# A change to a kernel

A Trainium2 kernel in raw Bass. Each change is traced through the code before it is run; then its result is given, and at the end why.

## The inputs

From the reference program:

~~~python
D_MODEL = 1024
BATCH = 1
SEQ = 256
DEPTH = 2
N_A_LAYERS = DEPTH // 2
N_B_LAYERS = DEPTH - N_A_LAYERS
HEAD_DIM = 64
A_HEADS = D_MODEL // (2 * HEAD_DIM)
A_VDIM = 2 * HEAD_DIM
A_QK_WIDTH = A_HEADS * 2 * HEAD_DIM
A_V_WIDTH = A_HEADS * A_VDIM
B_HEADS = D_MODEL // HEAD_DIM
B_WIDTH = B_HEADS * HEAD_DIM
FFN_HIDDEN = 256 * ((8 * D_MODEL // 3 + 255) // 256)
BLOCK_Q = 128
NUM_BUCKETS = 32
MAX_DISTANCE = 128
N_MOD = 9
EPS = 1e-6
DEPTH_2 = 1
N_MEM = 256
SC_WIDTH = D_MODEL
SC_KERNEL = 3
CF_WIDTH = D_MODEL
CF_KERNEL = 31
XA_HEADS = 4
XA_HEAD_DIM = D_MODEL // XA_HEADS
PEER_HEADS = 8
PEER_NKEYS = 128
PEER_TOPK = 16
PEER_QDIM = 256
PEER_HALF = PEER_QDIM // 2
PEER_EXPERTS = PEER_NKEYS * PEER_NKEYS
PEER_CHUNK = 128
IN_COLS = 3 * SC_WIDTH + 2 * CF_WIDTH + 2 * D_MODEL
_drawn_inputs = setup_inputs
def setup_inputs(seed=0):
    out = dict(first_inputs(seed))
    for name, value in second_inputs(seed + 1).items():
        if name != "x":
            out[name + "_2"] = value
    return out
def setup_inputs(seed=0):
    import zlib
    import numpy as np
    out = dict(_drawn_inputs(seed))
    spreads = {}
    factors = {'norm_g': 3.036,
     'a_lambda': 4.542,
     'a_subln_g': 3.97,
     'kv_ada_b': 3.365,
     'kv_norm_g': 4.913,
     'cf_b_pw1_2': 4.069,
     'cf_conv_b_2': 2.688,
     'cf_ln_g_2': 3.91,
     'cf_ln_b_2': 4.441,
     'cf_b_pw2_2': 3.095,
     'norm_xa_g_2': 8.0,
     'norm_mem_g_2': 7.204,
     'final_norm_g_2': 8.036,
     'norm_peer_g_2': 8.0,
     'peer_u_2': 2.673}
    for name, (base, spread) in spreads.items():
        noise = np.random.default_rng([zlib.crc32(name.encode()), seed]).standard_normal(out[name].shape)
        drawn = base * np.exp(spread * noise) if base else spread * noise
        out[name] = __import__('jax').numpy.asarray(drawn.astype(out[name].dtype))
    for name, factor in factors.items():
        out[name] = (out[name] * factor).astype(out[name].dtype)
    return out
~~~

## The kernel

This version passes the check below. Parts that the changes do not touch are left out, as marked.

~~~python
import math
from contextlib import ExitStack
import numpy as np
import concourse.bass as bass
from concourse import mybir
F32 = mybir.dt.float32
F32R = mybir.dt.float32r
U32 = mybir.dt.uint32
ACT = mybir.ActivationFunctionType
ALU = mybir.AluOpType
AX = mybir.AxisListType
P = 128
D = 1024
DC = D // P
SEQ = 256
TT = SEQ // P
# ... lines 17 to 46 left out
N_MEM, N_FINAL, N_MIX, N_XA, N_PEER = 7, 8, 9, 10, 11
# ... lines 48 to 51 left out
TILE = DC * 2 * P
# ... lines 53 to 70 left out
LIN = {}
# ... lines 72 to 95 left out
        ln.tile0, ln.chunk0, ln.unit0 = len(TILE_UNIT), len(FREE), unit
# ... lines 97 to 112 left out
        ln.unit_end, ln.freed_a, ln.freed_d = unit, counts["a"], counts["d"]
        LIN[name] = ln
# ... lines 115 to 121 left out
STEP0 = {"A": 0, "B": 8, "X": 16}
STEP_END = {"A": 8, "B": 16, "X": 18}
TAPS_IN_A, TAPS_IN_G, TAPS_IN_K, TAPS_IN_V, TAPS_IN_B = 13, 9, 9, 9, 3
RAW_TILES = 2
WIDE = SEQ + 2
RSET = {n: 8 * k for k, n in enumerate([2, 3, 6, N_XA, N_PEER])}
SHIFTED = (2, 3, 6)
# ... lines 129 to 142 left out
COEFS = [(n, n + BATCH) for n in range(0, N_ROWS - BATCH, BATCH)]
# ... lines 144 to 169 left out
def build_program(nc, a, out):
    ctx = ExitStack()
    with ctx:
# ... lines 173 to 177 left out
        KF = 1024
# ... lines 179 to 185 left out
        WORK_AT = X_AT + 2 * KF
# ... lines 187 to 203 left out
        row_pair = [place(f"row_pair{k}", at_, 2 * D) for k, at_ in enumerate(row_areas)]
# ... lines 205 to 209 left out
        XTOK = three(place("XTOK", SQ_AT, TT * D), TT)
# ... lines 211 to 217 left out
        VS = three(place("VS", VS_AT, TT * D), TT)
        EL = three(place("EL", VS_AT, DC * SEQ, F32R), DC)
        SUBR = three(place("SUBR", VS_AT, DC * SEQ), DC)
        HTOK = three(place("HTOK", VS_AT, TT * D), TT)
        X = three(place("X", X_AT, DC * SEQ), DC)
# ... lines 223 to 227 left out
        RAWS = {2: (EHX, ELX), 3: (EHX, ELX), 6: (EHX, ELX), N_XA: (HHX, HLX), N_PEER: (HHX, HLX)}
        first = place("first", WORK_AT + 6 * KF, 4 * TILE)
# ... lines 230 to 242 left out
        root = rinv = root_one[:, 0:SEQ]
# ... lines 244 to 280 left out
        QT = wk(0, 2048, DC, SEQ)
        KT = wk(2048, 2048, DC, SEQ)
        V = wk(4096, 2048, TT, D)
# ... lines 284 to 315 left out
        VX = three(place("VX", MOD_AT + TILE, TT * D), TT)
        gfin = mr(D)
# ... lines 318 to 334 left out
        RT = mr(TT)
        assert at_mr[0] <= 2 * TILE
        ps = ctx.enter_context(nc.psum_tensor("ps", [P, 8, 512], F32))
        ps_norm = ps[:, 4, 0:SEQ]
        ps_token = ps[:, 4, 0:TT]
        ps_direct = ps[:, 6, 0:4]
        ps_s = (ps[:, 5:7, :], ps[:, 2:5:2, :])
        ps_x = [ps[:, b, :].rearrange("p (a n) -> p a n", a=2) for b in (5, 6)]
# ... lines 343 to 351 left out
        def row_u(n):
            return row_pair[n % ROW_SLOTS][:, 0:D]
        def row_v(n):
            return row_pair[n % ROW_SLOTS][:, D:2 * D]
# ... lines 356 to 358 left out
        def first_tile(n):
            if n < 4:
                return first[:, n * TILE:(n + 1) * TILE]
# ... lines 362 to 414 left out
        freed = {"a": sem("freed_by_scalar"), "d": sem("freed_by_vector")}
        scores_done = sem("scores_done")
        logits_ready = sem("logits_ready")
        exp_ready = sem("exp_ready")
# ... lines 419 to 472 left out
        def _(sp):
# ... lines 474 to 512 left out
            for name in ("x_k0", "mix_a", "mix_g", "x_k1", "x_v", "mix_b", "sc_out", "cf_out", "mix_out", "x_q", "x_o"):
# ... lines 514 to 516 left out
            for t in range(TT):
# ... lines 518 to 521 left out
            for t in range(TT):
# ... lines 523 to 525 left out
            sp.wait_ge(out_written, 32 * TT)
        @block.gpsimd
        def _(pool):
# ... lines 529 to 537 left out
            def split(g, i=None):
                if g < N_TILES and LOW[g][0] == "p":
                    pool.wait_ge(hi_ready, at(i, BODY, g + 1))
                    nc.gpsimd.tensor_tensor(slot(w_lo, g), slot(raw, g), f32(slot(w_hi, g)), ALU.subtract
                                            ).then_inc(low["p"], 1)
# ... lines 543 to 605 left out
            presums(N_XA)
# ... lines 607 to 610 left out
            def gather(n):
# ... lines 612 to 621 left out
                if n == 14:
                    pool.wait_ge(sub_scores, TT * PH)
# ... lines 624 to 633 left out
        def _(pe):
            mm, turn = nc.tensor.matmul, nc.tensor.transpose
            def freed_wait(q, i):
                if i is None:
                    if BEFORE[q] is not None:
                        e, n = FREE[BEFORE[q]]
                        pe.wait_ge(freed[e], n)
                    return
                e, n = FREE[q - BANKS + 2 * BODY]
                pe.wait_ge(freed[e], i * BODY + (n - BODY))
            def product(out_, whole, split, k0, k1, first, last, left=False):
                for k in range(k0, k1):
                    for n, (u, v_) in enumerate(((0, 0), (0, 1), (1, 0))):
                        ops = (whole(u, k), split(v_, k))
                        ins = mm(out_, ops[1] if left else ops[0], ops[0] if left else ops[1],
                                 start=(first and k == k0 and n == 0), stop=(last and k == k1 - 1 and n == 2))
# ... lines 650 to 655 left out
            def feat_tile(name, t, i=None, mid=None, new=None, raw=False):
                ln = LIN[name]
                g = ln.tile0 + t
                tile_wait(g, i)
                w = wparts(g)
                second = name in ("x_k0", "x_k1", "sc_out", "mix_out", "x_q", "x_o")
                src = (EH, EL) if second else [p_[:, :, 0:SEQ] for p_ in RAWS[N_PEER]] if name == "pq" else (HH, HL)
                if new is not None and t == (RAW_TILES if raw else 0):
                    hi_sem, lo_sem, n0 = (eh_ready, el_ready, ESET[new]) if second else (hh_ready, hl_ready, SET[new])
                    for part in range(2):
                        for m in range(2):
                            q = ln.chunk0 + 2 * t + m
                            if part == 0:
                                freed_wait(q, i)
                            for k in range(DC):
                                if m == 0:
                                    pe.wait_ge((hi_sem, lo_sem)[part], n0 + k + 1)
                                for u in range(2 - part):
                                    last = mm(ps[:, BANK[q], 0:SEQ], w[u][:, k, m * P:(m + 1) * P], src[part][:, k, :],
                                              start=(part == 0 and k == 0 and u == 0), stop=(part == 1 and k == DC - 1))
                            if part == 1:
                                last.then_inc(units_done, 1)
                    return
                for m in range(2):
                    q = ln.chunk0 + 2 * t + m
                    freed_wait(q, i)
                    if m == 1 and mid is not None:
                        mid()
                    o = ps[:, BANK[q], 0:SEQ]
                    wk_ = lambda u, k: w[u][:, k, m * P:(m + 1) * P]
                    xk_ = lambda u, k: src[u][:, k, :]
                    last = product(o, wk_, xk_, 0, DC, True, True)
                    last.then_inc(units_done, 1)
            def raw_tile(name, t, n, mid=None):
# ... lines 690 to 698 left out
                for k in range(DC):
                    if t == 0:
                        pe.wait_ge(raw_hi, RSET[n] + k + 1)
                    for m in range(2):
                        for u in range(2):
                            mm(outs[m], w[u][:, k, m * P:(m + 1) * P], hi[:, k, 0:wide], start=(k == 0 and u == 0), stop=False)
                    if t == 0:
                        pe.wait_ge(raw_lo, RSET[n] + k + 1)
                    for m in range(2):
                        last = mm(outs[m], w[0][:, k, m * P:(m + 1) * P], lo[:, k, 0:wide], start=False, stop=(k == DC - 1))
# ... lines 709 to 712 left out
            def tok_tile(name, t, mid=None):
# ... lines 714 to 718 left out
                for m in range(TT):
                    q = ln.chunk0 + TT * t + m
# ... lines 721 to 726 left out
            def norm_sum(n, ks=range(DC)):
                for k in ks:
# ... lines 729 to 733 left out
                    last = mm(ps_norm, ones[:, :], SQ[:, k, :], start=(k == 0), stop=(k == DC - 1))
                    if k == DC - 1:
                        last.then_inc(sumsq_ready, 1)
            def ffn(f, w_in, w_out, new, nxt, ada, raw_n=None):
# ... lines 738 to 740 left out
                t0 = RAW_TILES if raw else 0
# ... lines 742 to 744 left out
                pe.wait_ge(freed["a"], FREE[ln.chunk0][1] - 1)
                pe.wait_ge(freed["d"], FREE[ln.chunk0 + 1][1] - 1)
                with pe.Fori(0, 3) as i:
                    for t in range(t0, t0 + BODY):
                        feat_tile(w_in, t, i=i, new=new, raw=raw)
                for t in range(18 + t0, 22):
                    feat_tile(w_in, t, mid=(lambda: norm_sum(N_MEM)) if not more and t == 21 else None)
# ... lines 752 to 759 left out
                    if m == 0:
                        pe.wait_ge(hidden_lo, 2 + FC * f + WO_K * (half + 1))
                    w = wparts(g)
                    product(ps[:, BANK[q], 0:SEQ], lambda u, k: w[u][:, k - WO_K * half, :],
                            lambda u, k: (GUH, GUL)[u][:, k, :], WO_K * half, WO_K * (half + 1), half == 0, half == 1
                            ).then_inc(units_done, 1)
                if more and nxt not in RSET:
                    norm_sum(nxt)
            def residual(name, new, nxt):
                for t in range(4):
                    feat_tile(name, t, new=new)
            def attention(kind):
                s0, s1 = STEP0[kind], STEP_END[kind]
# ... lines 773 to 797 stand in the diff
                                r = slice(64 * m, 64 * m + 64)
                                for n, (q_, k_) in enumerate(((QTH, KH), (QTL, KH), (QTH, KL))):
                                    last = mm(o, q_[r, c, qt * P:(qt + 1) * P], k_[r, c, 0:nk], start=(n == 0), stop=(n == 2))
                        last.then_inc(scores_done, 1)
                def squares_sum(b):
                    pe.wait_ge(sub_sq, b + 1)
                    if b == 2:
                        pe.wait_ge(sub_root, 1)
                    mm(ps[:, SUB_BANK[b], :], ones[:, :], SQ[:, 2 * b:2 * b + 2, :], start=True, stop=True
                       ).then_inc(sub_sum, 1)
                def turn_probs(s):
                    pe.wait_ge(probs_ready, 2 * s + 2)
                    if s:
                        pe.wait_ge(probsT_ready, s)
                    for m in range(1 if kind == "A" else 2):
                        bank = PT_BANK[m]
                        blocks = [(0, 0), (0, 1), (1, 1)] if kind != "X" else [(0, 0), (0, 1), (1, 0), (1, 1)]
                        for b, (k, qt) in enumerate(blocks):
                            last = turn(ps[:, bank, b * P:(b + 1) * P], PR[:, qt, m, k * P:(k + 1) * P], ident[:, :])
                    last.then_inc(turned, 1)
                def values(s):
                    c = s - s0
                    pe.wait_ge(probsT_ready, s + 1)
                    if s:
                        pe.wait_ge(attn_ready, s)
                    if kind == "X":
                        for m in range(2):
                            for e in range(2):
                                f = (2 * c + m) * hw + e * P
                                for k in range(2):
                                    last = mm(ps[:, m, e * SEQ:(e + 1) * SEQ], v[:, k, f:f + P],
                                              PT[s % 2][:, m, k * SEQ:(k + 1) * SEQ], start=(k == 0), stop=(k == 1))
                    else:
                        for m in range(1 if kind == "A" else 2):
                            f = c * P + m * hw
                            rows = slice(m * hw, m * hw + hw)
                            mm(ps[rows, 0, 0:SEQ], v[:, 0, f:f + hw], PT[s % 2][:, m, 0:SEQ], start=True, stop=False)
                            last = mm(ps[rows, 0, P:SEQ], v[:, 1, f:f + hw], PT[s % 2][:, m, SEQ:SEQ + P],
# ... lines 836 to 842 stand in the diff
                    if s + 2 < s1:
                        scores(s + 2)
                    if kind == "A" and s - s0 in (3, 5, 7):
                        squares_sum((s - s0 - 3) // 2)
                    turn_probs(s)
                    if s > s0:
                        values(s - 1)
                values(s1 - 1)
                if kind == "A":
                    squares_sum(3)
            pe.wait_ge(vec_consts, 1)
            pe.wait_ge(consts_ready, 3)
            pe.wait_ge(small_loaded, 64)
            mm(ps[0:A_HEADS, OUT_BANKS[0], :], table[:, :], onehot, start=True, stop=True).then_inc(units_done, 8)
# ... lines 857 to 860 left out
            for m in range(4):
                for k in range(DC):
                    w = mod_ring[:, (k // 4) * TILE:(k // 4 + 1) * TILE].rearrange("p (k n) -> p k n", k=4)
                    last = mm(ps_direct[:, m:m + 1], w[:, k % 4, m * P:(m + 1) * P], c_act[:, k:k + 1],
# ... lines 865 to 867 left out
            for t in range(4):
                feat_tile("a_q", t, new="n1")
            for t in range(4):
                feat_tile("a_k", t)
            for t in range(4):
                tok_tile("a_v", t)
            pe.wait_ge(freed["a"], LIN["a_v"].freed_a)
            pe.wait_ge(freed["d"], LIN["a_v"].freed_d)
            attention("A")
            pe.wait_ge(attn_ready, STEP_END["A"])
# ... lines 878 to 882 left out
            for t in range(2, 4):
                feat_tile("s_k", t, new="n3", raw=True)
# ... lines 885 to 892 left out
            for m in range(TT):
                freed_wait(ln.chunk0 + 6 + m, None)
            for k in range(DC):
                for m in range(TT):
# ... lines 897 to 903 left out
            for t in range(4):
                feat_tile("b_q", t, new="n5")
            pe.wait_ge(freed["d"], LIN["b_q"].freed_d)
# ... lines 907 to 911 left out
            feat_tile("x_k0", 0, mid=lambda: norm_sum(N_FINAL))
            feat_tile("x_k0", 1, mid=lambda: norm_sum(N_MIX))
            for t in range(16):
                feat_tile("mix_a", t, new="n8")
            for t in range(8):
                feat_tile("mix_g", t)
            for t in range(2):
                feat_tile("x_k1", t)
            for t in range(4):
                tok_tile("x_v", t)
            for t in range(4):
                feat_tile("mix_b", t)
            for t in range(4):
                feat_tile("sc_out", t, new="c3")
                if t == 0:
                    for k in range(DC):
                        pe.wait_ge(conv_done, k + 1)
                        last = mm(ps_norm, ones[:, :], Z[:, k, :], start=(k == 0), stop=(k == DC - 1))
                    last.then_inc(mean_sum, 1)
                if t == 1:
                    for k in range(DC):
                        pe.wait_ge(ln_sq, k + 1)
                        last = mm(ps_norm, ones[:, :], SQ[:, k, :], start=(k == 0), stop=(k == DC - 1))
                    last.then_inc(ln_sum, 1)
            for t in range(4):
                feat_tile("cf_out", t, new="cf")
            residual("mix_out", "merged", N_XA)
            raw_tile("x_q", 0, N_XA, mid=lambda: norm_sum(N_XA))
# ... lines 940 to 953 stand in the diff
            residual("x_o", "attX", N_PEER)
            def head_scores(h):
                e, n = FREE[LIN["pq"].chunk0 + 2 * h + 1]
                pe.wait_ge(freed[e], n)
                for t in range(TT):
                    if h == 0:
                        pe.wait_ge(token_root, 1)
                    if 0 < h < 3:
                        pe.wait_ge(tok_ready, 2 * (h - 1) + t + 1)
                    elif h:
                        pe.wait_ge(s_ready, 2 * (h - 1) + t + 1)
                    if h == 0 and t == 0:
                        pe.wait_ge(sub_loaded, 16)
                    for p_ in range(2):
                        last = mm(ps[:, SUBKEY_BANK[t], p_ * NK:(p_ + 1) * NK], QP[:, 2 * h + p_, t * P:(t + 1) * P],
# ... lines 969 to 978 left out
            def token_sums():
# ... lines 980 to 982 left out
                for t in range(TT):
                    for k in ks:
                        last = mm(ps_token[:, t:t + 1], SQ[:, k, t * P:(t + 1) * P], ones[:, 0:1],
# ... lines 986 to 988 left out
            for t in range(1, 8):
                feat_tile("pq", t, mid=lambda: head_scores(t - 1))
                if t <= TT:
# ... lines 992 to 994 left out
            pe.wait_ge(freed["a"], LIN["pq"].freed_a)
            for t in range(TT):
                for c in range(2):
                    last = mm(ps[:, 2 * t + c, :], ident[:, :], XTOK[:, t, c * 512:(c + 1) * 512], start=True, stop=False)
                last.then_inc(x_summed, 1)
            for t in range(TT):
                with pe.Fori(0, ROUNDS) as i:
                    for d in range(DIAGS):
                        k = d // len(MATRIX_ROWS) * BATCH + MATRIX_ROWS[d % len(MATRIX_ROWS)]
                        pe.wait_ge(diag_ready, i * DIAGS + (t * ROUNDS * DIAGS + d + 1))
                        for c in range(2):
                            last = mm(ps[:, 2 * t + c, :], diag[:, d, :], row_v(k)[:, c * 512:(c + 1) * 512],
# ... lines 1007 to 1009 left out
                for c in range(2):
                    last = mm(ps[:, 2 * t + c, 0:P], mask[:, 0:P], mask[:, 0:P], start=False, stop=True)
                last.then_inc(sums_done, 1)
        @block.scalar
        def _(act):
            step = Chain(act, act_step)
            f = nc.scalar.activation
            def split(g, i=None):
                if g >= N_TILES:
                    return
                act.wait_ge(w_loaded[g % RING], at(i, 16 * BODY // RING, 16 * (g // RING + 1)))
                if g >= RING:
                    act.wait_ge(units_done, at(i, 2 * BODY, TILE_UNIT[g - RING]))
                f(slot(w_hi, g), slot(raw, g), ACT.Copy).then_inc(hi_ready, 1)
# ... lines 1024 to 1030 left out
            def square(n, k, ready=None):
                if ready is not None:
                    act.wait_ge(freed["d"], ready)
# ... lines 1034 to 1039 left out
            def raw_high(n, k, ready):
                g = NORMS[n][0]
                act.wait_ge(freed["d"], ready)
                f(RAWS[n][0][:, k, 0:SEQ], X[:, k, :], ACT.Copy,
                  scale=gain[:, k:k + 1] if n in SHIFTED else prm[:, g + k:g + k + 1]).then_inc(raw_hi, 1)
# ... lines 1045 to 1059 left out
            def norm_root(n):
                act.wait_ge(sumsq_ready, RANK[n] + 1)
                f(root[:, :], ps_norm, ACT.Sqrt, scale=1.0 / D, bias=eps[:, :]).then_inc(root_ready, 1)
# ... lines 1063 to 1078 left out
            def take(name, q, dst, func=ACT.Copy, **kw):
                q = LIN[name].chunk0 + q
                act.wait_ge(units_done, CHUNK_UNIT[q])
                assert FREE[q][0] == "a"
                f(dst, ps[:, BANK[q], 0:SEQ], func, **kw).then_inc(freed["a"], 1)
            def bias_part(k):
# ... lines 1085 to 1089 left out
                elif k % 2 == 0:
# ... lines 1091 to 1097 left out
            def ffn(n, w_in, w_out, nxt, ada, raw_n=None):
# ... lines 1099 to 1101 left out
                t0 = RAW_TILES if raw else 0
                def slot_(t, i=None):
# ... lines 1104 to 1108 left out
                    act.wait_ge(freed["d"], at(i, BODY, FREE[q + 1][1] - 2))
                    f(silu[:, t % 2, :], ps[:, BANK[q], 0:SEQ], ACT.Silu).then_inc(freed["a"], 1)
                    act.wait_ge(freed["d"], at(i, BODY, FREE[q + 1][1]))
# ... lines 1112 to 1114 left out
                if raw:
                    split(ln.tile0 + 3)
                    split(ln.tile0 + 4)
                    for t in range(RAW_TILES):
                        q = ln.chunk0 + 2 * t
                        act.wait_ge(raw_scaled, 2 * (n // 2) + t + 1)
                        act.wait_ge(freed["d"], FREE[q + 1][1] - 2)
                        f(silu[:, t % 2, :], TX[:, 2 * t, 0:SEQ], ACT.Silu, bias=TX[:, 2 * t, SEQ:SEQ + 1]).then_inc(freed["a"], 1)
                        act.wait_ge(freed["d"], FREE[q + 1][1])
# ... lines 1124 to 1164 left out
            def exps(s):
                par = s % 2
                kind = STEPS[s][0]
                for qt in range(TT):
                    act.wait_ge(logits_ready, 2 * s + qt + 1)
                    if s >= 2:
                        act.wait_ge(probs_ready, 2 * s + qt - 3)
                    nk = SEQ if kind == "X" or qt == 1 else P
                    for m in range(2):
                        b = 2 * qt + m
                        src, sign = (ps_x[qt][:, m, 0:nk], 1.0) if kind == "X" else (LG[:, qt, m, 0:nk], -1.0)
                        last = f(EX[par][:, qt, m, 0:nk], src, ACT.Exp, bias=nmax[:, par, b:b + 1], scale=sign,
                                 accum_out=rowsum[:, par, b:b + 1])
                    last.then_inc(exp_ready, 1)
            def sub_sqrt(b):
                act.wait_ge(sub_sum, b + 1)
                f(SUBR[:, 2 * b:2 * b + 2, :].rearrange("p a n -> p (a n)"), ps[:, SUB_BANK[b], :], ACT.Sqrt, scale=1.0 / P,
# ... lines 1182 to 1185 left out
            def attention(kind):
                s0, s1 = STEP0[kind], STEP_END[kind]
                def output(s):
                    c = s - s0
# ... lines 1190 to 1195 left out
                    if kind != "A" or c % 2:
# ... lines 1197 to 1200 left out
                    elif kind == "B":
                        f(HH[:, c, :], OT[:, c, :], ACT.Copy).then_inc(hh_ready, 1)
                    elif c % 2:
                        f(SQ[:, c - 1:c + 1, :], OT[:, c - 1:c + 1, :], ACT.Square).then_inc(sub_sq, 1)
                def turned_copy(s):
# ... lines 1206 to 1209 left out
                    for m in range(1 if kind == "A" else 2):
# ... lines 1211 to 1214 left out
                exps(s0)
                for s in range(s0, s1):
                    if s + 1 < s1:
                        exps(s + 1)
                    turned_copy(s)
                    if kind == "A" and s - s0 in (3, 5, 7):
                        sub_sqrt((s - s0 - 3) // 2)
                    if s > s0:
                        output(s - 1)
                    if kind == "A" and s - s0 == 6:
                        sub_high(0)
                        sub_high(1)
                    if kind == "A" and s - s0 == 7:
                        sub_high(2)
                output(s1 - 1)
# ... lines 1230 to 1244 left out
            act.sem_inc(freed["a"], 6)
# ... lines 1246 to 1260 left out
            for t in range(4):
# ... lines 1262 to 1264 left out
                for m in range(2):
                    q = 2 * t + m
                    take("a_q", q, QT[:, q, :], scale=HD ** -0.5)
# ... lines 1268 to 1270 left out
            for t in range(4):
# ... lines 1272 to 1274 left out
                take("a_v", 2 * t, V[:, 0, t * 256:(t + 1) * 256])
            attention("A")
# ... lines 1277 to 1291 left out
            for t in range(4):
# ... lines 1293 to 1295 left out
                take("s_v", 2 * t, VS[:, 0, t * 256:(t + 1) * 256])
# ... lines 1297 to 1299 left out
            step(f(f_t, f_t, ACT.Exp, scale=-1.0))
# ... lines 1301 to 1304 left out
            for t in range(4):
# ... lines 1306 to 1308 left out
                for q in (2 * t, 2 * t + 1):
                    qq = LIN["b_q"].chunk0 + q
                    act.wait_ge(units_done, CHUNK_UNIT[qq])
                    f(QTH[:, q, :], ps[:, BANK[qq], 0:SEQ], ACT.Copy, scale=HD ** -0.5).then_inc(qh_ready, 1)
# ... lines 1313 to 1327 left out
            def begin_taps(c):
                act.wait_ge(freed["d"], FREE[LIN["mix_a"].chunk0 + 4 * c + 3][1])
                f(C3[:, c, :], U[:, c, 0:SEQ], ACT.Copy, scale=col("sc_w", c))
                f(Z[:, c, :], CV[:, c, 0:SEQ], ACT.Identity, scale=col("cf_w", c), bias=col("cf_conv_b", c))
                f(SQ[:, c, :], CV[:, c, 1:1 + SEQ], ACT.Copy, scale=col("cf_w", 8 + c)).then_inc(first_taps, 1)
            for c in range(DC):
# ... lines 1334 to 1336 left out
                if c >= 2:
                    act.wait_ge(freed["d"], FREE[LIN["mix_a"].chunk0 + 4 * (c - 2) + 3][1])
                take("mix_a", 4 * c, T0[:, c % 2, :])
                split(LIN["mix_a"].tile0 + 2 * c + 3)
                take("mix_a", 4 * c + 2, T1[:, c % 2, :], ACT.Sigmoid, bias=col("cf_b_pw1", 8 + c))
            for t in range(8):
# ... lines 1343 to 1345 left out
                for q in (2 * t, 2 * t + 1):
                    take("mix_g", q, SG[:, q, :] if q < DC else CG[:, q - DC, :], ACT.Sigmoid)
            for t in range(2):
                split(LIN["x_k1"].tile0 + t + 2)
                for q in (2 * t, 2 * t + 1):
                    take("x_k1", q, KTX[:, 4 + q, :])
            for t in range(4):
                split(LIN["x_v"].tile0 + t + 2)
                for m in range(TT):
                    take("x_v", 2 * t + m, VX[:, m, t * 256:(t + 1) * 256])
            def short_high(k):
                act.wait_ge(freed["d"], FREE[LIN["mix_b"].chunk0 + k][1])
# ... lines 1358 to 1369 left out
            f(ZB, ps_norm, ACT.Copy, scale=1.0 / D).then_inc(mean_ready, 1)
# ... lines 1371 to 1375 left out
            f(root[:, :], ps_norm, ACT.Sqrt, scale=1.0 / D, bias=eps[:, :]).then_inc(ln_root, 1)
            act.wait_ge(units_done, LIN["mix_b"].unit_end)
            for k in range(DC):
                act.wait_ge(ln_scaled, k // 4 + 1)
                f(Z[:, k, :], Z[:, k, :], ACT.Silu, scale=col("ln_g", k), bias=col("ln_b", k)).then_inc(ln_ready, 1)
# ... lines 1381 to 1386 left out
            def merged_high(k):
                act.wait_ge(freed["d"], FREE[LIN["cf_out"].chunk0 + k][1])
                f(EH[:, k, :], SG[:, k, :], ACT.Copy).then_inc(eh_ready, 1)
            for t in range(4):
                split(LIN["cf_out"].tile0 + t + 2)
                if t:
                    merged_high(2 * t - 2)
                    merged_high(2 * t - 1)
            merged_high(6)
            merged_high(7)
            residual("mix_out", N_XA)
            split(LIN["x_q"].tile0 + 2)
            norm_root(N_XA)
            norm_high(N_XA, second=True)
            turned_copy, output = attention("X")
            s0, s1 = STEP0["X"], STEP0["X"] + 1
# ... lines 1403 to 1416 stand in the diff
            split(LIN["pq"].tile0 + 2)
            act.wait_ge(sumsq_ready, RANK[N_PEER] + 1)
            f(RT, ps_token, ACT.Sqrt, scale=1.0 / D, bias=eps[:, :]).then_inc(token_root, 1)
            def sub_copies(h):
                for t in range(TT):
                    act.wait_ge(sub_scores, 2 * h + t + 1)
                    f(S[t][:, 2 * h:2 * h + 2, :].rearrange("p a n -> p (a n)"), ps[:, SUBKEY_BANK[t], 0:2 * NK],
                      ACT.Copy, scale=RT[:, t:t + 1]).then_inc(s_ready, 1)
            def tok_copies(j):
                for half in range(2):
                    act.wait_ge(tok_turned, 2 * j + half + 1)
                    f(XTOK[:, j, half * 512:(half + 1) * 512], ps[:, SUBKEY_BANK[half], :], ACT.Copy).then_inc(tok_ready, 1)
            for t in range(8):
# ... lines 1430 to 1434 left out
                take("pq", 2 * t, QP[:, 2 * t, :])
                take("pq", 2 * t + 1, QP[:, 2 * t + 1, :])
                if 0 < t <= TT:
# ... lines 1438 to 1443 left out
            def diagonals(first, last):
                for n in range(first, last):
# ... lines 1446 to 1450 left out
                    f(diag[:, (used - 1) % DIAGS, :], ident[:, :], ACT.Copy, scale=CF[:, n:n + 1]).then_inc(diag_ready, 1)
            def length(t):
# ... lines 1453 to 1455 left out
                f(YS[:, t:t + 1], YS[:, t:t + 1], ACT.Sqrt, scale=1.0 / D, bias=eps[:, :]).then_inc(yroot_ready, 1)
            for g in range(AHEAD):
                gates_exp(g)
            for j, (first, last) in enumerate(COEFS):
                act.wait_ge(dots_done, last)
                f(DOT[:, first:last], DOT[:, first:last], ACT.Gelu).then_inc(gelu_ready, 1)
                act.wait_ge(cf_ready, j + 1)
                diagonals(first, last)
# ... lines 1464 to 1470 left out
        def _(dve):
            step = Chain(dve, dve_step)
            v = nc.vector
            def split(g, i=None):
                if g < N_TILES and LOW[g][0] == "v":
                    dve.wait_ge(hi_ready, at(i, BODY, g + 1))
                    v.tensor_tensor(slot(w_lo, g), slot(raw, g), f32(slot(w_hi, g)), ALU.subtract
                                    ).then_inc(low["v"], 1)
# ... lines 1479 to 1502 left out
            def norm(n, src, name=None, mods_done=None, dst=None, lows=True, rooted=None):
                g, m0 = NORMS[n]
                dst = T if dst is None else dst
                if m0 is not None and n not in SHIFTED:
                    dve.wait_ge(mods_ready, summed((mods_done - 1) // 2))
                    step(v.scalar_tensor_tensor(gain[:, :], mods[:, m0 + 8:m0 + 16], 1.0, prm[:, g:g + 8],
                                                ALU.add, ALU.mult))
                if n in RANK and n > 0:
                    dve.wait_ge(root_ready, RANK[n] + 1)
                    step(v.reciprocal(rinv[:, :], root[:, :]))
                if rooted is not None:
                    rooted()
                def low(k):
                    dve.wait_ge(hh_ready, SET[name] + k + 1)
                    v.scalar_tensor_tensor(HL[:, k, :], T[:, k, :], mods[:, m0 + k:m0 + k + 1], f32(HH[:, k, :]),
                                           ALU.add, ALU.subtract).then_inc(hl_ready, 1)
                for k in range(DC):
                    gk = prm[:, g + k:g + k + 1] if m0 is None else gain[:, k:k + 1]
                    v.scalar_tensor_tensor(dst[:, k, :], src[:, k, :], gk, rinv[:, :], ALU.mult, ALU.mult
                                           ).then_inc(t_ready, 1)
                if m0 is not None and lows:
                    for k in range(DC):
                        low(k)
                return low
# ... lines 1527 to 1546 left out
            def take(name, q, op):
                q = LIN[name].chunk0 + q
                dve.wait_ge(units_done, CHUNK_UNIT[q])
                assert FREE[q][0] == "d"
                op(ps[:, BANK[q], 0:SEQ]).then_inc(freed["d"], 1)
            def ffn(n, w_in, w_out, gate0, nxt, ada, raw_n=None, begin=None):
# ... lines 1553 to 1555 left out
                t0 = RAW_TILES if raw else 0
                def slot_(t, i=None):
# ... lines 1558 to 1566 left out
                    dve.wait_ge(freed["a"], at(i, BODY, FREE[q - 1][1]))
                    dve.wait_ge(hidden_lo, at(i, BODY, FC * n + t + 1))
                    v.tensor_tensor(graw[:, t % 2, :], ps[:, BANK[q], 0:SEQ], silu[:, t % 2, :], ALU.mult
                                    ).then_inc(freed["d"], 1)
                if raw:
                    split(ln.tile0 + 3)
                    dve.wait_ge(hl_ready, SET[{2: "n2", 6: "n6"}[raw_n]] + DC)
                    for t in range(RAW_TILES):
# ... lines 1575 to 1577 left out
                    for t in range(RAW_TILES):
                        q = ln.chunk0 + 2 * t
                        dve.wait_ge(raw_scaled, 2 * (n // 2) + t + 1)
                        dve.wait_ge(freed["a"], FREE[q][1])
                        dve.wait_ge(hidden_lo, FC * n + t + 1)
                        v.scalar_tensor_tensor(graw[:, t % 2, :], TX[:, 2 * t + 1, 0:SEQ], TX[:, 2 * t + 1, SEQ:SEQ + 1], silu[:, t % 2, :],
                                               ALU.add, ALU.mult).then_inc(freed["d"], 1)
# ... lines 1585 to 1594 left out
                for m in range(DC):
# ... lines 1596 to 1603 left out
                    if not more and m == 1:
                        norm(N_MEM, MEM, dst=MEM)
# ... lines 1606 to 1611 left out
                    take(w_out, m, lambda p: v.scalar_tensor_tensor(
# ... lines 1613 to 1618 left out
            def residual(name, nxt, gate0=None):
                for t in range(4):
# ... lines 1621 to 1624 left out
                    for q in (2 * t, 2 * t + 1):
                        if gate0 is None:
                            take(name, q, lambda p: v.tensor_tensor(X[:, q, :], p, X[:, q, :], ALU.add))
                        else:
                            take(name, q, lambda p: v.scalar_tensor_tensor(
# ... lines 1630 to 1632 left out
            def logits(s):
# ... lines 1634 to 1641 left out
                for qt in range(TT):
                    u = 2 * s + qt
                    dve.wait_ge(scores_done, u + 1)
                    if s:
                        dve.wait_ge(exp_ready, u - 1)
                    if kind == "X":
                        v.reduce_max(nmax[:, par, 2 * qt:2 * qt + 2], ps_x[qt], axis=AX.X, negate=True
                                     ).then_inc(logits_ready, 1)
                        continue
                    nk = SEQ if qt == 1 else P
                    for m in range(2):
                        if kind == "A":
                            b = bias[:, c, SEQ - nk:SEQ]
                        else:
                            b = decay[:, 2 * c + m, :] if qt else decay0[:, m, :]
                        last = v.tensor_tensor_reduce(out=LG[:, qt, m, 0:nk], in0=ps_s[qt][:, m, 0:nk], in1=b,
                                                      scale=-1.0, scalar=3.0e38, op0=ALU.add, op1=ALU.min,
                                                      accum_out=nmax[:, par, 2 * qt + m:2 * qt + m + 1])
                    last.then_inc(logits_ready, 1)
            def probs(s):
                kind, c = STEPS[s]
                par = s % 2
                dve.wait_ge(exp_ready, 2 * s + 2)
                r = rscale[:, par, :]
                step(v.reciprocal(r, rowsum[:, par, :]))
                if kind == "A":
# ... lines 1668 to 1670 left out
                if kind == "A":
                    for qt, nk in ((0, P), (1, SEQ)):
                        step(v.tensor_scalar(PR[:, qt, 0, 0:nk], EX[par][:, qt, 0, 0:nk], r[:, 2 * qt:2 * qt + 1], None,
                                             ALU.mult), lag=1)
                    for qt, nk in ((0, P), (1, SEQ)):
                        if qt:
                            dve.wait_ge(dve_step, step.n)
                        v.scalar_tensor_tensor(PR[:, qt, 0, 0:nk], EX[par][:, qt, 1, 0:nk], r[:, 2 * qt + 1:2 * qt + 2],
                                               PR[:, qt, 0, 0:nk], ALU.mult, ALU.add).then_inc(probs_ready, 1)
                    return
                for qt in range(TT):
                    nk = SEQ if kind == "X" or qt == 1 else P
                    v.tensor_tensor(PR[:, qt, :, 0:nk], EX[par][:, qt, :, 0:nk],
                                    r[:, 2 * qt:2 * qt + 2].unsqueeze(2).broadcast_to([P, 2, nk]), ALU.mult
# ... lines 1685 to 1693 left out
            def attention(kind):
                s0, s1 = STEP0[kind], STEP_END[kind]
                logits(s0)
                for s in range(s0, s1):
                    if s + 1 < s1:
                        logits(s + 1)
                    if kind == "B" and s - s0 + 3 < DC:
                        key_low(s - s0 + 3)
                    probs(s)
                    if kind == "A" and s - s0 >= 4:
                        sub_norm(s - s0 - 4)
# ... lines 1705 to 1710 left out
            dve.sem_inc(freed["d"], 2)
# ... lines 1712 to 1723 left out
            step(v.reciprocal(rinv[:, :], root[:, :]))
# ... lines 1725 to 1729 left out
            norm(0, X, "n0", 8)
# ... lines 1731 to 1736 left out
            norm(1, X, "n1", 24)
# ... lines 1738 to 1743 left out
            for t in range(4):
# ... lines 1745 to 1748 left out
                for q in (2 * t, 2 * t + 1):
                    take("a_k", q, lambda p: v.tensor_copy(KT[:, q, :], p))
            for t in range(4):
# ... lines 1752 to 1754 left out
                take("a_v", 2 * t + 1, lambda p: v.tensor_copy(V[:, 1, t * 256:(t + 1) * 256], p))
            dve.wait_ge(bias_loaded, 16)
            attention("A")
# ... lines 1758 to 1762 left out
            norm(2, X, "n2", 36)
            ffn(1, "f01_in", "f01_out", MOD_L0 + 64, 3, 36, raw_n=2, begin=lambda: raw_begin(3, 44))
            split(LIN["s_k"].tile0 + 2)
            norm(3, X, "n3", 44)
            split(LIN["s_k"].tile0 + 3)
            mod_take(27)
            for t in range(4):
# ... lines 1770 to 1775 left out
                for q in (2 * t, 2 * t + 1):
                    if t < RAW_TILES:
                        dve.wait_ge(hl_ready, SET["n3"] + DC)
                        raw_out("s_k", 2 * RAW_TILES - 1)
                        step(v.tensor_tensor(TX[:, q, 0:SEQ + 1], raw_out("s_k", q), rinv_one, ALU.mult))
                        v.tensor_scalar(KS[:, q, :], TX[:, q, 0:SEQ], TX[:, q, SEQ:SEQ + 1], None, ALU.add
                                        ).then_inc(freed["d"], 1)
                        continue
                    take("s_k", q, lambda p: v.tensor_copy(KS[:, q, :], p))
            low4 = norm(4, X, "n4", 52, lows=False)
            for t in range(4):
# ... lines 1787 to 1790 left out
                take("s_v", 2 * t + 1, lambda p: v.tensor_copy(VS[:, 1, t * 256:(t + 1) * 256], p))
# ... lines 1792 to 1797 left out
            norm(5, X, "n5", 68)
            mod_take(37)
            for t in range(4):
                mod_tile(76 + t)
                split(LIN["b_q"].tile0 + t + 2)
                for q in (2 * t, 2 * t + 1):
                    dve.wait_ge(qh_ready, q + 1)
                    take("b_q", q, lambda p: v.scalar_tensor_tensor(QTL[:, q, :], p, HD ** -0.5, f32(QTH[:, q, :]),
# ... lines 1806 to 1816 left out
            norm(6, X, "n6", 80)
            ffn(3, "f11_in", "f11_out", MOD_L1 + 64, N_FINAL, None, raw_n=6)
            norm(N_FINAL, X, dst=X)
            split(LIN["mix_a"].tile0)
            for q in range(2):
                take("x_k0", q, lambda p: v.tensor_copy(KTX[:, q, :], p))
            v.memset(U[:, :, 0:SCK - 1], 0.0)
            step(v.memset(CV[:, :, 0:CFK - 1], 0.0))
            norm(N_MIX, X)
            split(LIN["mix_a"].tile0 + 1)
            for q in range(2, 4):
                take("x_k0", q, lambda p: v.tensor_copy(KTX[:, q, :], p))
            mix = LIN["mix_a"].chunk0
            def convolution():
                for c in range(DC):
                    if c == 0:
                        dve.wait_ge(freed["d"], FREE[mix + 3][1])
                    else:
                        dve.wait_ge(first_taps, c)
                    for k in range(0 if c == 0 else 2, CFK):
# ... lines 1837 to 1840 left out
                        elif k == 1:
# ... lines 1842 to 1862 left out
            for c in range(DC):
                split(LIN["mix_a"].tile0 + 2 * c + 2)
                dve.wait_ge(freed["a"], FREE[mix + 4 * c][1])
                take("mix_a", 4 * c + 1, lambda p: v.tensor_tensor(U[:, c, SCK - 1:], p, T0[:, c % 2, :], ALU.mult))
                split(LIN["mix_a"].tile0 + 2 * c + 3)
                dve.wait_ge(freed["a"], FREE[mix + 4 * c + 2][1])
                take("mix_a", 4 * c + 3, lambda p: v.scalar_tensor_tensor(
                    CV[:, c, CFK - 1:], p, col("cf_b_pw1", c), T1[:, c % 2, :], ALU.add, ALU.mult))
                if c == 0:
                    dve.wait_ge(freed["d"], FREE[mix + 3][1])
                    short(0)
                elif c > 1:
# ... lines 1875 to 1887 left out
            for t in range(4):
# ... lines 1889 to 1891 left out
                for q in (2 * t, 2 * t + 1):
                    take("mix_b", q, lambda p: v.tensor_tensor(C3[:, q, :], p, C3[:, q, :], ALU.mult))
                more_taps(TAPS_IN_B)
            def short_out(t):
                for q in (2 * t, 2 * t + 1):
                    take("sc_out", q, lambda p: v.tensor_tensor(SG[:, q, :], p, SG[:, q, :], ALU.mult))
# ... lines 1898 to 1901 left out
            dve.wait_ge(freed["a"], LIN["mix_g"].freed_a)
# ... lines 1903 to 1912 left out
            step(v.reciprocal(rinv[:, :], root[:, :]))
            for half in (slice(0, 4), slice(4, 8)):
                v.tensor_tensor(Z[:, half, :], Z[:, half, :], rinv[:, :].unsqueeze(1).broadcast_to([P, 4, SEQ]),
                                ALU.mult).then_inc(ln_scaled, 1)
            short_out(2)
            split(sc + 5)
            short_out(3)
            for t in range(4):
                split(LIN["cf_out"].tile0 + t + 2)
                for q in (2 * t, 2 * t + 1):
                    qq = LIN["cf_out"].chunk0 + q
                    dve.wait_ge(units_done, CHUNK_UNIT[qq])
                    step(v.scalar_tensor_tensor(CG[:, q, :], ps[:, BANK[qq], 0:SEQ], col("b_pw2", q), CG[:, q, :],
                                                ALU.add, ALU.mult))
# ... lines 1927 to 1938 stand in the diff
            split(LIN["x_q"].tile0 + 5)
            logits(s1)
            probs(s1)
            residual("x_o", N_PEER)
            split(LIN["pq"].tile0 + 2)
            dve.wait_ge(token_root, 1)
            v.reciprocal(RT, RT).then_inc(token_scale, 1)
            def post(ins):
                ins.then_inc(dve_step, 1)
                step.n += 1
                return step.n
            def upto(mark):
                dve.wait_ge(dve_step, mark)
# ... lines 1952 to 2043 left out
            def coefficients(j):
                first, last = COEFS[j]
                dve.wait_ge(gelu_ready, j + 1)
                v.tensor_tensor(CF[:, first:last], DOT[:, first:last], GT[:, first:last], ALU.mult).then_inc(cf_ready, 1)
            def weighted(n, j):
# ... lines 2049 to 2051 left out
                if n % SLOTS_PER_TILE == VECTOR_ROWS[0]:
                    dve.wait_ge(x_summed, TT)
# ... lines 2054 to 2083 left out
            dve.wait_ge(gpeer_loaded, 16 * TT)
            for t in range(TT):
                v.scalar_tensor_tensor(HTOK[:, t, :], XTOK[:, t, :], RT[:, t:t + 1], HTOK[:, t, :], ALU.mult, ALU.mult
                                       ).then_inc(htok_ready, 1)
            dve.wait_ge(htok_ready, TT)
# ... lines 2089 to 2131 left out
def kernel(**inputs):
# ... lines 2133 to 2156 left out
    a["a_q"], a["a_k"], a["a_v"] = (tiles(qkv[:, n * D:(n + 1) * D]) for n in range(3))
    a["a_o"] = tiles(x["a_w_o"][0])
    a["s_k"], a["s_v"] = tiles(x["kv_w"][:, :D]), tiles(x["kv_w"][:, D:])
# ... lines 2160 to 2165 left out
    a["x_k"], a["x_v"] = tiles(x["w_kv_2"][0][:, :D]), tiles(x["w_kv_2"][0][:, D:])
    a["x_q"], a["x_o"], a["pq"] = tiles(x["w_q_2"][0]), tiles(x["w_xo_2"][0]), tiles(x["w_peer_q_2"][0])
    ada = cat([x["ada_w"][0], x["kv_ada_w"], x["ada_w"][1]], axis=1)
    across = ada.reshape(2, 4, P, ADA_TILES // 2, PAIR).transpose(3, 0, 2, 1, 4).reshape(ADA_TILES, P, TILE)
    ada = ada.reshape(D, ADA_TILES, 2, P).transpose(1, 3, 2, 0).reshape(ADA_TILES, P, TILE)
# ... lines 2171 to 2195 left out
    out = nc.dram_tensor("out", (TT, P, D), _mybir.dt.float32, kind="ExternalOutput").ap()
    build_program(nc, aps, out)
    r = _run(nc, [arrays], core_ids=[0])
    return r.results[0]["out"].reshape(1, SEQ, D)
~~~

## The check

Each version is built for the chip and then run in the instruction-level simulator with its race detector on. The run must end, and the outputs must be finite and agree with the reference within bounds. A version can fail by a data race, a semaphore race, a deadlock, NaN or inf, wrong values, a read of memory that it has not written, or a refusal by the build. The simulator fills memory that was never written with NaN and refuses most reads of bytes that still belong to an earlier tile.

## Change 1, to the kernel above

~~~diff
--- before.py
+++ after.py
@@ -773,25 +773,32 @@
                 kt = KTX if kind == "X" else KT
                 v = {"A": V, "B": VS, "X": VX}[kind]
                 hw = {"A": 128, "B": 64, "X": 256}[kind]
+                def wide_scores(s):
+                    c = s - s0
+                    if s > s0:
+                        pe.wait_ge(exp_ready, 2 * s)
+                    for m in range(2):
+                        if s == s0:
+                            pe.wait_ge(freed["d"], LIN["x_q"].freed_d - 2 + 2 * m)
+                        for qt in range(TT):
+                            for e in range(2):
+                                cc = 4 * c + 2 * m + e
+                                last = mm(ps_x[qt][:, m, :], QT[:, cc, qt * P:(qt + 1) * P], kt[:, cc, :],
+                                          start=(e == 0), stop=(e == 1))
+                            if m == 1:
+                                last.then_inc(scores_done, 1)
                 def scores(s):
                     c = s - s0
                     for qt in range(TT):
                         u = 2 * s + qt
-                        if s and kind == "X" and s > s0:
-                            pe.wait_ge(exp_ready, u - 1)
-                        elif s:
+                        if s:
                             pe.wait_ge(logits_ready, u - 1)
-                        nk = SEQ if kind == "X" or qt == 1 else P
+                        nk = SEQ if qt == 1 else P
                         if kind == "B":
                             pe.wait_ge(kl_ready, c + 1)
                         for m in range(2):
-                            o = (ps_x if kind == "X" else ps_s)[qt][:, m, 0:nk]
-                            if kind == "X":
-                                for e in range(2):
-                                    cc = 4 * c + 2 * m + e
-                                    last = mm(o, QT[:, cc, qt * P:(qt + 1) * P], kt[:, cc, 0:nk],
-                                              start=(e == 0), stop=(e == 1))
-                            elif kind == "A":
+                            o = ps_s[qt][:, m, 0:nk]
+                            if kind == "A":
                                 r = slice(64 * m, 64 * m + 64)
                                 last = mm(o, QT[r, c, qt * P:(qt + 1) * P], kt[r, c, 0:nk], start=True, stop=True)
                             else:
@@ -836,7 +843,7 @@
                                       start=False, stop=True)
                     last.then_inc(pv_done, 1)
                 if kind == "X":
-                    return scores, turn_probs, values
+                    return wide_scores, turn_probs, values
                 scores(s0)
                 scores(s0 + 1)
                 for s in range(s0, s1):
@@ -940,14 +947,13 @@
             raw_tile("x_q", 1, N_XA)
             scores, turn_probs, values = attention("X")
             s0, s1 = STEP0["X"], STEP0["X"] + 1
-            pe.wait_ge(freed["d"], LIN["x_q"].freed_d)
             scores(s0)
             feat_tile("x_q", 2, new="n10", raw=True)
+            feat_tile("x_q", 3)
             turn_probs(s0)
-            feat_tile("x_q", 3)
-            values(s0)
             pe.wait_ge(freed["a"], LIN["x_q"].freed_a)
             scores(s1)
+            values(s0)
             turn_probs(s1)
             values(s1)
             pe.wait_ge(attn_ready, STEP_END["X"])
@@ -1403,14 +1409,14 @@
             split(LIN["x_q"].tile0 + 3)
             exps(s0)
             split(LIN["x_q"].tile0 + 4)
-            for q in (4, 5):
-                take("x_q", q, QT[:, q, :], scale=(D // 4) ** -0.5)
+            for t in range(2, 4):
+                for q in (2 * t, 2 * t + 1):
+                    take("x_q", q, QT[:, q, :], scale=(D // 4) ** -0.5)
+                if t == 2:
+                    split(LIN["x_q"].tile0 + 5)
             turned_copy(s0)
-            split(LIN["x_q"].tile0 + 5)
-            for q in (6, 7):
-                take("x_q", q, QT[:, q, :], scale=(D // 4) ** -0.5)
+            exps(s1)
             output(s0)
-            exps(s1)
             turned_copy(s1)
             output(s1)
             residual("x_o", N_PEER)
@@ -1927,12 +1933,14 @@
                     v.tensor_tensor(SG[:, q, :], SG[:, q, :], CG[:, q, :], ALU.add).then_inc(freed["d"], 1)
             residual("mix_out", N_XA)
             split(LIN["x_q"].tile0 + 2)
-            norm(N_XA, X)
+            def scaled(first):
+                for q in (first, first + 1):
+                    take("x_q", q, lambda p: v.scalar_tensor_tensor(QT[:, q, :], p, (D // 4) ** -0.5, rinv[:, :],
+                                                                    ALU.mult, ALU.mult))
+            norm(N_XA, X, rooted=lambda: scaled(0))
+            scaled(2)
+            s0, s1 = STEP0["X"], STEP0["X"] + 1
             split(LIN["x_q"].tile0 + 3)
-            for q in range(2 * RAW_TILES):
-                take("x_q", q, lambda p: v.scalar_tensor_tensor(QT[:, q, :], p, (D // 4) ** -0.5, rinv[:, :],
-                                                                ALU.mult, ALU.mult))
-            s0, s1 = STEP0["X"], STEP0["X"] + 1
             logits(s0)
             split(LIN["x_q"].tile0 + 4)
             probs(s0)
~~~

### Trace

1. Hunks in the diff's order.
 - PE `attention`: new `wide_scores` for X, m outer and qt inner, writing `ps_x` (PSUM banks 5 and 6). It waits on `exp_ready` or `freed["d"]` and increments `scores_done`. `scores` loses its X branches.
 - PE return: `wide_scores` replaces `scores` for X.
 - PE main: the whole-`freed_d` wait goes. `feat_tile("x_q", 3)` moves before `turn_probs(s0)`, and `values(s0)` moves after `scores(s1)`.
 - ACT: takes 6 and 7 move before `turned_copy(s0)`; `exps(s1)` moves before `output(s0)`.
 - DVE: takes 0 and 1 move inside `norm` through `rooted`; takes 2 and 3 follow it, before `split(+3)`.

2. Counts of `wide_scores`. Here s0 = 16 and s1 = 17. For s = 17 the wait is `exp_ready` >= 34. `exps(s)` increments once per qt, so 34 is reached when `exps(16)` ends. `scores_done` rises at m = 1 for qt 0 and then qt 1, two per step, and `logits` waits on 2s+1 and 2s+2. Both halves of a bank are complete by then, because matmuls complete in program order. Counts agree.

3. Are `QT` chunks ready for each m? For s = 16, c = 0: m = 0 reads cc 0 and 1, m = 1 reads cc 2 and 3. The waits are `freed_d - 2` and `freed_d`. DVE frees x_q chunks 0 to 3 in that order, and ACT frees 4 to 7, so `freed_d - 2` means chunks 0 and 1 are done. For s = 17, cc 4 to 7 are covered by `pe.wait_ge(freed["a"], LIN["x_q"].freed_a)`. This closes.

4. Accumulation groups: does the m = 1 start destroy m = 0? The Trainium skill's PSUM page says `first_mm` clears bits over the whole bank and not data. Each (m, qt) group runs e = 0 then e = 1 with no other group of that bank between them, so m = 0 is finished when m = 1 starts. The sums stand.

5. DVE move. `rooted()` runs after `step(v.reciprocal(rinv...))`, and the adjacent normalisation reads `rinv` under the same `step`. Take 0 needs raw tile 0 on PE; that tile needs `raw_hi` and `raw_lo`, with no printed need of this norm's `T`. `scaled(2)` needs raw tile 1. `split(+3)` feeds `feat_tile` 3, which follows `scores(s0)`, so takes 2 and 3 do not wait on it. No cycle appears.

6. ACT order against PE. ACT now does `exps(s0)`, takes 4 to 7, `turned_copy(s0)`, `exps(s1)`, `output(s0)`. PE does `feat_tile` 2 and 3, `turn_probs(s0)`, `freed["a"]`, `scores(s1)`, `values(s0)`. `exps(s1)` needs `logits(s1)`, which needs `scores(s1)`, which needs takes 4 to 7 and `exp_ready` 34. All precede it on ACT, so no deadlock.

7. The moved `feat_tile("x_q", 3)`: can it write banks 5 or 6 while `ps_x` of step 16 is still read? It writes `ps[:, BANK[q], 0:SEQ]` for chunks 6 and 7. The `BANK` table is left out, so its values must be bounded by what the old order requires.
 - Old PE order: `scores(s0)`, feat 2, `turn_probs(s0)`, feat 3, `values(s0)`.
 - Feat 2 came right after `scores(s0)`, with `ps_x` unread: chunks 4 and 5 are not in banks 5 or 6.
 - `turn_probs(s0)` wrote `PT_BANK` while ACT could still be in takes 4 and 5: chunks 4 and 5 are not in `PT_BANK`.
 - Feat 3 followed `turn_probs(s0)` with `turned_copy(s0)` perhaps pending: chunks 6 and 7 are not in `PT_BANK`.
 - `values(s0)` wrote banks 0 and 1 once `probsT_ready` reached 17, with takes 6 and 7 coming later on ACT: chunks 6 and 7 are not in banks 0 or 1.
 - Bank 4 holds `ps_norm`, used amid other products, so it is evidently outside the product rotation.

8. `PT_BANK` itself. In A and B, `scores(s+2)` is issued before `turn_probs(s)`, so `PT_BANK` avoids 2, 4, 5 and 6; output bank 0 may also be pending, so it avoids 0. It is two of {1, 3, 7}.
 - {3, 7}: chunks 6 and 7 lie in {2, 5, 6}. Two distinct banks must include 5 or 6.
 - {1, 3}: chunks 6 and 7 lie in {2, 5, 6, 7}, chunks 4 and 5 in {0, 2, 7}. Choosing {2, 7} for 6 and 7 leaves only bank 0 for 4 and 5, which need two.
 - {1, 7}: the same count, with 3 in place of 7.
 So, granting four distinct banks in rotation, chunk 6 or 7 sits in bank 5 or 6.

9. What orders the old feat 3 after the `ps_x` readers? `turn_probs(s0)` begins `pe.wait_ge(probs_ready, 2 * s + 2)`. `probs` on DVE waits `exp_ready` 34, which ends ACT's reads of `ps_x`. That wait kept feat 3 off banks 5 and 6.

10. What orders the new feat 3? Before it PE has feat 2, with `eh_ready`, `el_ready`, weight waits and `freed_wait`. Chunk 6's `freed_wait` covers an earlier product of its bank, not `logits` or `exps`, which increment `logits_ready` and `exp_ready` instead. The weight split for tile +3 stands before `exps(s0)` on ACT and before `logits(s0)` on DVE, so it does not cover those reads. No printed wait separates feat 3 from DVE's `reduce_max` or ACT's Exp on `ps_x`. Columns 0 to 255 are also the m = 0 scores, so bytes overlap as well as banks. The skill's PSUM page warns that a TensorE write with another engine's read in one bank and quadrant is a collision, and hardware does not arbitrate it.

11. `turn_probs(s1)` against `output(s0)`: formerly ACT's order put `output(s0)` before `exps(s1)`, and so before `probs(s1)`. Now nothing does. With `PT_BANK` {3, 7} banks 0 and 1 are untouched; with a 1 in it this would be a second conflict. `values(s1)` waits `attn_ready`, so that overwrite is ordered.

12. Forecast. Counts, accumulation and dependencies hold. The fault expected first is feat 3 of x_q overwriting a bank of `ps_x` with no order against the step-16 logits and exponentials: an access race in PSUM, which a race detector would report before final values are compared. The remaining doubt is the hidden `BANK` table.

Verdict before the run: it fails with a data race (chance of passing: 13 in 100).

### Result

The version passed the check. It also gave the right result on a Trainium2 chip.

## Why change 1 passed

A near version deadlocked:

~~~text
DeadlockException: Deadlock detected!
simulate(): machine quiescent with 15 timeline(s) still parked — deadlock:
  Core 0: DVE waits for ACT, ACT waits for DVE.
  The program has branches, so an instruction said to be still to come may never run.
  Core 0: DVE is stuck at I-18860 (TensorTensor, kernel.py:1481): hi_ready (Sem107) is 237 and must be >= 238. ACT I-15299 (Activation, kernel.py:1029
~~~

From that version to this one:

~~~diff
--- before.py
+++ after.py
@@ -1410,9 +1410,11 @@
             exps(s0)
             split(LIN["x_q"].tile0 + 4)
-            for q in range(4, 8):
-                take("x_q", q, QT[:, q, :], scale=(D // 4) ** -0.5)
+            for t in range(2, 4):
+                for q in (2 * t, 2 * t + 1):
+                    take("x_q", q, QT[:, q, :], scale=(D // 4) ** -0.5)
+                if t == 2:
+                    split(LIN["x_q"].tile0 + 5)
             turned_copy(s0)
             exps(s1)
-            split(LIN["x_q"].tile0 + 5)
             output(s0)
             turned_copy(s1)
~~~

The place where the near version broke is the order of three ACT pieces: the split of x_q tile +5, `exps(s1)` and the takes. On DVE, `split(LIN["x_q"].tile0 + 5)` stands before `logits(s1)` and begins `dve.wait_ge(hi_ready, at(i, BODY, g + 1))`. In the printed lines only ACT's `split` increments `hi_ready`. `exps(s1)` on ACT waits `logits_ready`, which `logits(s1)` raises. So ACT must issue split +5 before `exps(s1)`. The new lines `if t == 2:` / `split(LIN["x_q"].tile0 + 5)` do so, between takes 5 and 6.

The near version placed that split after `exps(s1)`. The message gives the cycle: DVE waits for ACT and ACT for DVE, with DVE at a TensorTensor where `hi_ready` is 237 and must be 238. That is the subtraction in DVE's `split`. The text is cut off after ACT I-15299, likely the split's Copy still to come; that ACT is parked in `exps(s1)` is likely too, from the code. The rule is from the code: a queue runs in order, and a wait is met only if its increment is not behind a wait on something that the waiter issues only after its own wait.

The moved `feat_tile("x_q", 3)` rests on `BANK`, which is not printed. The pass shows that the simulator found no conflict; the correct chip result is a separate run.

The trace in hindsight. Step 8 went wrong at "granting four distinct banks in rotation". Nothing printed gives that: `BANK`, `BANKS` and `BEFORE` are left out, and step 7 also put bank 4 outside the rotation as "evidently". If chunk 6 shared the bank of chunk 4, for example, `freed_wait` would hold it behind ACT's take of chunk 4, which follows `exps(s0)`. Steps 9, 10 and 12 then took the guessed bank as a finding. The printed lines left the race unproved.

Step 1 omitted the move of `split(LIN["x_q"].tile0 + 5)`, and step 6 wrote "no deadlock" without it. Reading DVE's `split(LIN["x_q"].tile0 + 5)` just before `logits(s1)` against ACT's list would have shown the cycle to test and the line that prevents it.

Step 11's possible conflict depends on `PT_BANK`, also not printed. The passing version keeps that PE and ACT order and no conflict was reported, so bank 1 is likely not in `PT_BANK`.

To carry over. When work is reordered on one in-order queue, check each moved increment, weight splits included, against waits that stand before the other engine's reply. Do not turn an unprinted bank table into a conflict by assuming that its banks are distinct.
